# A change to a kernel

A Trainium2 kernel in raw Bass. Each change is traced through the code before it is run; then its result is given, and at the end why.

## The inputs

From the reference program:

~~~python
D_MODEL = 1024
BATCH = 1
SEQ = 256
DEPTH = 2
N_A = DEPTH // 2
N_B = DEPTH - N_A
N_DENSE = (DEPTH + 1) // 2
N_MOE = DEPTH // 2
N_MEM = 256
M_HEADS = 4
M_HEAD_DIM = 64
M_W = M_HEADS * M_HEAD_DIM
A_HEADS = 4
A_QK_DIM = 96
A_V_DIM = 192
A_CHUNK = 64
A_QK_W = A_HEADS * A_QK_DIM
A_V_W = A_HEADS * A_V_DIM
A_IN = 2 * A_QK_W + 2 * A_V_W + 2 * A_HEADS + M_W
MIX_A = A_V_W + M_W
B_HEADS = 6
Q_LORA = 384
KV_LORA = 256
QK_NOPE = 128
QK_ROPE = 64
V_HEAD = 128
B_QK_HEAD = QK_NOPE + QK_ROPE
B_IN = Q_LORA + M_W
MIX_B = B_HEADS * V_HEAD + M_W
ROPE_THETA = 10000.0
Q_BLOCK = 128
D_FF = 3584
N_EXPERTS = 8
TOP_K = 2
EPS = 1e-6
kernel_name = "yoco_mlstm_mla_memory_moe_block"
~~~

The reference program's inputs, by name, type and shape:

~~~text
x: float32 [1, 256, 1024]
mem: float32 [1, 256, 1024]
positions: int32 [1, 256]
a_norm: float32 [1, 1024]
a_w_in: float32 [1, 1024, 2568]
a_gate_bias: float32 [1, 8]
a_head_norm: float32 [1, 768]
a_w_out: float32 [1, 1024, 1024]
b_norm: float32 [1, 1024]
b_w_in: float32 [1, 1024, 640]
b_q_a_norm: float32 [1, 384]
b_w_uq: float32 [1, 384, 1152]
b_q_head_norm: float32 [1, 192]
b_w_out: float32 [1, 1024, 1024]
kv_norm: float32 [1024]
w_dkv: float32 [1024, 320]
kv_a_norm: float32 [256]
w_ukv: float32 [256, 1536]
k_head_norm: float32 [192]
mem_norm: float32 [2, 1024]
mem_w_kv: float32 [2, 1024, 512]
mem_q_norm: float32 [2, 64]
mem_k_norm: float32 [2, 64]
ffn_norm: float32 [2, 1024]
dense_w_gate_up: float32 [1, 1024, 7168]
dense_w_down: float32 [1, 3584, 1024]
moe_router: float32 [1, 1024, 8]
moe_w_gate_up: float32 [1, 8, 1024, 7168]
moe_w_down: float32 [1, 8, 3584, 1024]
~~~

## The kernel

This version passes the check below. Parts that the changes do not touch are left out, as marked.

~~~python
from contextlib import ExitStack
import numpy as np
import concourse.bass as bass
from concourse import mybir
ALU = mybir.AluOpType
ACT = mybir.ActivationFunctionType
AX = mybir.AxisListType
F32 = mybir.dt.float32
FR = mybir.dt.float32r
I32 = mybir.dt.int32
U32 = mybir.dt.uint32
P = 128
# ... lines 13 to 16 left out
CAP = 128
NEG = -float(2.0 ** 100)
ROPE_THETA = 10000.0
def build(nc, T, out):
    SEQ, D = T["x"].shape[1:]
    NT = SEQ // P
    KD = D // P
# ... lines 24 to 37 left out
    FF = T["dense_w_down"].shape[1]
# ... lines 39 to 60 left out
    FB = 2 * P
    NB = FF // FB
    PER = 3 * NB
    W = 2 * FB
    FFN = [("gu", 0, 0), ("gu", 0, 1)]
    for b in range(1, NB):
        FFN += [("gu", b, 0), ("gu", b, 1), ("dn", b - 1, 0)]
    FFN.append(("dn", NB - 1, 0))
    assert NB % 2 == 0 and PER % SLOTS == 0 and PER % CUTS == 0 and len(FFN) == PER
    EB = 4 * P
    NBE = FF // EB
    PERE = 6 * NBE
# ... lines 73 to 115 left out
    with ExitStack() as ctx:
# ... lines 117 to 119 left out
        def S(name):
            if name not in sems:
                sems[name] = ctx.enter_context(nc.semaphore(name))
            return sems[name]
        PS = ctx.enter_context(nc.psum_tensor("PS", [P, 8, 512], F32))
# ... lines 125 to 135 left out
        xT = sb("xT", [P, KD, SEQ])
# ... lines 137 to 148 left out
        before = sb("before", [P, P])
# ... lines 150 to 191 left out
        tflat = xT[:, :, :].rearrange("p a b -> p (a b)")
# ... lines 193 to 217 left out
        mPT = xT[:, :, :].rearrange("p a b -> p (a b)").rearrange("p (t h m q) -> p t h m q", t=NT, h=MH, m=2)
# ... lines 219 to 221 left out
        silE, hnE = carve(0, EB)[0:CAP], carve(NT * FB, EB)[0:CAP]
        hhiE, hloE = (h[:, :, :].rearrange("p a s -> p (a s)")[:, 0:4 * CAP].rearrange("p (c s) -> p c s", s=CAP)
# ... lines 224 to 230 left out
        kR = carve(6912, NT * BH, ROPE)
        zS = carve(7680, NT, KVL + ROPE)
        cqS = carve(8320, NT, QL)
        qR = xflat[:, 2 * D - NT * BH * ROPE:2 * D].rearrange("p (c n) -> p c n", n=ROPE)
        mqS1 = carve(9088, NT, MW)
        mqT1 = carve(9600, 2, SEQ)
        qTn = xT[:, 0:BH, :]
        tmp = xflat[:, 0:NT * BH * ROPE].rearrange("p (c n) -> p c n", n=ROPE)
        krot = rot[:, 0:2].rearrange("p a t n -> p (a t n)").rearrange("p (t n) -> p t n", t=NT)
        sqF, ksq, qsq = xflat, arena[:, 2304:2304 + NT * BH * NOPE], carve(7680, NT, BH, QKH)
        vF = mix[:, :, 0:BH * VH].rearrange("p t (h b) -> p t h b", b=VH)
        Pb = carve(5376, BH, 384)
        PT = carve(0, BH, 384)
        o = 2 * NT * FB
        Sx = carve(o, NT, CAP); o += NT * CAP
        tok_f = carve(o, NT); o += NT
        gate, gate_next = carve(o, 1)[0:CAP], carve(o + 1, 1)[0:CAP]; o += 2
        xe_ = slice(0, CAP)
        NC = PASSES * NE
        iota = carve(o, CAP); o += CAP
        iotai = arena[:, o:o + CAP].bitcast(I32); o += CAP
        m8 = carve(o, NT, 8); o += NT * 8
        idxf = carve(o, NT, 8); o += NT * 8
        idx8 = arena[:, o:o + NT * 8].bitcast(U32).rearrange("p (a b) -> p a b", a=NT); o += NT * 8
        oh1 = carve(o, NT, NE); o += NT * NE
        oh2 = carve(o, NT, NE); o += NT * NE
        picked = carve(o, NT + 1, NE); o += (NT + 1) * NE
        first_slot = carve(o, CAP); o += CAP
        key = carve(o, NT); o += NT
        ranks = carve(o, NT, NE); o += NT * NE
        hits = carve(o, 2, NT, NE); o += 2 * NT * NE
        place_at = carve(o, 3, 2 * NT); o += 6 * NT
        place_i = arena[:, o:o + 2 * NT].bitcast(I32); o += 2 * NT
        pay = carve(o, 2, NT, 3); o += 6 * NT
        raw = carve(o, 2, 3)[0:CAP]; o += 6
        count_e = carve(o, NE); o += NE
        blank = carve(o, CAP, 3)[0:NC + 1]; o += 3 * CAP
        put_next = arena[:, o:o + 1].bitcast(I32)[0:CAP]; o += 1
        gt2 = carve(o, 16); o += 16
        assert o <= 9728
        cnt_i = sb("cnt_i", [P, 1], I32)
        xg_d = nc.dram_tensor("xg", [SEQ, D], F32)
        xg = xg_d.ap()
        acc = nc.dram_tensor("acc", [SEQ + CAP, D], F32).ap()
        table_d = nc.dram_tensor("slot_table", [(NC + 1) * CAP, 3], F32).ap()
        tok_i = arena[:, o:o + NT].bitcast(I32); o += NT
        slot_tok = arena[:, o:o + 1].bitcast(I32)[0:CAP]; o += 1
        pause = arena[0:1, o:o + 1]; o += 1
        put_tok = arena[:, o:o + 1].bitcast(I32)[0:CAP]; o += 1
        pause2 = arena[0:1, o:o + 1]; o += 1
        put_at = arena[:, o:o + NT][0:CAP]; o += NT
# ... lines 282 to 287 stand in the diff
            return v.rearrange("p a (h w) -> p a h w", w=W)
        nview = {
            "mem": (memS, None, D), "x0": (xres[:, :, :], None, D),
            "mk0": (nat(kS, MD), None, MD), "mk1": (nat(kS, MD), None, MD),
            "mq0": (nat(mqS, MD), None, MD), "hm": (nat(mix[:, :, 0:avw], AV), None, AV),
            "x1": (xres[:, :, :], None, D), "x2": (xres[:, :, :], None, D),
            "ckv": (zS[:, :, 0:KVL], None, KVL), "cq": (cqS, None, QL), "mq1": (nat(mqS1, MD), None, MD),
            "kh": (kF, None, NOPE), **{f"qh{g}": (qF.rearrange("p (t h) n -> p t h n", t=NT)[:, :, 2 * g:2 * g + 2], None, QKH) for g in range(BH // 2)},
            "x3a": (xres[:, 0:1, :], None, D), "x3b": (xres[:, 1:2, :], None, D),
        }
        SUMMED = {"x1": (1, 3), "x2": (4, 6), "x3a": (7,), "x3b": (9,)}
        KEPT = {"x0": rx, "mem": rm, "x1": rx, "x2": rx, "ckv": rkv, "cq": rcq, "x3a": rx[:, 0:1], "x3b": rx[:, 1:2]}
        OWN_SUMS = ("mem", "x0", "x1", "x2", "ckv", "cq", "x3a", "x3b")
        squares_no, m = {}, 0
        for name in NORMS:
            m += name not in OWN_SUMS
            squares_no[name] = m
        def sums(name):
            return sumsq[:, nidx[name] % 2, :]
        def groups(name):
            v = nview[name][0]
            return int(np.prod(v.shape[1:-1]))
        def shaped(tile, name):
            v = nview[name][0]
            t = tile[:, 0:groups(name)]
            if len(v.shape) == 4:
                t = t.rearrange("p (a b) -> p a b", a=v.shape[1])
            return t
        def sq_of(name):
            v = nview[name][0]
            n = int(np.prod(v.shape[1:]))
            if name in ("mq0", "mk0"):
                base = tflat[:, 1024:1024 + n]
            elif name == "mq1":
                base = xflat[:, 0:n]
            else:
                at = {"hm": 5632, "mk1": 5632 + NT * avw}[name]
                base = arena[:, at:at + n]
            if len(v.shape) == 4:
                return base.rearrange("p (a b c) -> p a b c", a=v.shape[1], b=v.shape[2])
            return base.rearrange("p (a b) -> p a b", a=v.shape[1])
        def bcast(ap, n):
            return bass.AP(ap.tensor, ap.offset, [list(d) for d in ap.ap] + [[0, n]])
        gcol = {}
        at = 0
        for name, n in (("a_norm", KD), ("b_norm", KD), ("kv_norm", KD), ("mem0", KD), ("mem1", KD), ("ffn0", KD),
                        ("ffn1", KD), ("head", avw // P), ("q_a", QL // P), ("kv_a", KVL // P),
                        ("memq0", 1), ("memq1", 1), ("memk0", 1), ("memk1", 1), ("kh", 1), ("qh", 1)):
            gcol[name] = at
            at += n
        assert at == NG
# ... lines 339 to 348 left out
        def turned_hidden(b):
            return PS[:, turn_bank(b), :].rearrange("p (a s) -> p a s", a=2) if b == NB - 1 else hT
        def hidden(b):
            return (xhi[:, 0:2, :], xlo[:, 0:2, :]) if b == NB - 1 else (hhi[:, :, :], hlo[:, :, :])
        REST = range(2, NB - 2, 2)
# ... lines 354 to 393 left out
        def _(sp):
# ... lines 395 to 433 left out
            def load_expert(i, gu, dn, dn_before):
                for b in range(NBE):
# ... lines 436 to 442 left out
                    for q in range(6):
# ... lines 444 to 449 left out
                        elif b == 0:
                            fill_expert(h, gu, dn_before, NBE - 1, q)
# ... lines 452 to 469 left out
            for q in (4, 5):
# ... lines 471 to 473 left out
                fill_expert(h, None, dn_end, NBE - 1, q)
# ... lines 475 to 591 left out
        def _(act):
            def square(name):
# ... lines 594 to 596 left out
                if name not in OWN_SUMS:
                    if squares_no[name] > 1:
                        act.wait_ge(S("sums"), e)
                    nc.scalar.activation(sq_of(name), v, ACT.Square, scale=float(w) ** -0.5).then_inc(S("squares"), 1)
# ... lines 601 to 603 left out
                junk = {"mem": mflat, "x3a": mflat, "x3b": mflat[:, D:2 * D], "cq": xflat[:, 1024:2048]}.get(name, xflat)
                for g in range(groups(name)):
                    if name == "mem":
                        act.wait_ge(S(f"mem_in{g}"), 16)
                    if name == "x0":
                        act.wait_ge(S(f"x_in{g}"), 16)
                    if name in SUMMED:
                        act.wait_ge(S("x_sum"), SUMMED[name][g])
                    last = nc.scalar.activation(junk[:, g * w:(g + 1) * w], v[:, g], ACT.Square, scale=float(w) ** -0.5, accum_out=sums(name)[:, g:g + 1])
                last.then_inc(S("sums"), 1)
            def y_out():
                nc.scalar.activation(ys, PS[0:CAP, 4:6, :].rearrange("p a n -> p (a n)"), ACT.Copy, scale=gate[:, 0:1]).then_inc(S("y_out"), 1)
            def x_high(i, by_vector=False):
                if is_first(i):
                    for half, (there, done) in enumerate((("half_gathered", "half_xhi"), ("gathered", "xhi_ready"))):
                        act.wait_ge(S(there), 1)
                        nc.scalar.activation(xhi[:, half * KH:(half + 1) * KH, xe_], PS[:, 6 + half, 0:KH * CAP].rearrange("p (k n) -> p k n", n=CAP),
                                             ACT.Copy).then_inc(S(done), 1)
                    return
                act.wait_ge(S("gathered"), i + 1)
                src = xsT if by_vector else PS[:, 6:8, 0:4 * CAP].rearrange("p a (k n) -> p a k n", n=CAP)
                nc.scalar.activation(xhi[:, :, xe_], src, ACT.Copy).then_inc(S("xhi_ready"), 1)
            def hi_of(n, r=None):
                act.wait_ge(S("through"), count(r, 3, FFN0 + n - CUTS + 1))
                h = place[FFN0 + n]
                act.wait_ge(S(f"slot_full{h}"), count(r, 16, filled_at[FFN0 + n]))
                nc.scalar.activation(whi[:, (FFN0 + n) % CUTS, :], ring[:, h * SLOT:(h + 1) * SLOT], ACT.Copy).then_inc(S("highs"), 1)
            def block(b, r=None):
                for n in cut_item(b):
                    hi_of(n, r)
                act.wait_ge(S("through"), count(r, 3, FFN0 + gu_item(b) + 2))
                for t in range(NT):
                    last = nc.scalar.activation(sil[:, t], PS[:, gu_bank(b) + t, 0:FB], ACT.Silu, scale=rx[:, t:t + 1])
                last.then_inc(S("silu"), 1)
                if next_item(b) < PER:
                    hi_of(next_item(b), r)
                else:
                    front_hi(item["dkv.0"])
                act.wait_ge(S("h_turned"), count(r, 1, b + 1))
                if 0 < b < NB - 1:
                    act.wait_ge(S("through"), count(r, 3, FFN0 + dn_item(b - 1) + 1))
                nc.scalar.activation(hidden(b)[0], turned_hidden(b), ACT.Copy).then_inc(S("h_high"), 1)
            def dense():
                for b in (0, 1):
                    block(b)
                with act.Fori(0, len(REST)) as r:
                    for b in (2, 3):
                        block(b, r)
                for b in (NB - 2, NB - 1):
                    block(b)
            def expert_hi(i, b, q):
                m, h, j = expert_slot(i, b, q)
# ... lines 656 to 664 stand in the diff
                    if b == 0 and not first:
                        expert_hi(i, 0, 0)
# ... lines 667 to 673 stand in the diff
                    if b > 0 or not first:
                        expert_hi(i, b, 4)
                        expert_hi(i, b, 5)
                    else:
                        expert_hi(i, 1, 0)
                    act.wait_ge(S("through"), upto(i, PERE, NS + expert_item(i, b, 3) + 1))
                    nc.scalar.activation(silE, PS[0:CAP, expert_bank(i, b), :], ACT.Silu).then_inc(S("silu"), 1)
                    if b < NBE - 1:
                        if b > 0 or not first:
                            expert_hi(i, b + 1, 0)
                        expert_hi(i, b + 1, 1)
                if not last:
                    x_high(i + 1, by_vector=not first)
            def mem_softmax(l, bank):
                for t in range(NT):
                    act.wait_ge(S("mem_max"), NT * l + t + 1)
                    for h in range(MH):
                        c = t * MH + h
                        last = nc.scalar.activation(mP[:, t, h], PS[:, bank + 2 * t + h % 2, (h // 2) * 256:(h // 2 + 1) * 256],
                                                    ACT.Exp, bias=sbias[:, c:c + 1], scale=float(MD) ** -0.5,
                                                    accum_out=ssum[:, c:c + 1])
                    last.then_inc(S("mem_exp"), 1)
            def mem_turned(l, tb):
                for b in range(2):
                    act.wait_ge(S("mem_pt"), 4 * l + 2 * b + 1)
                    nc.scalar.activation(mPT[:, b, 0:2].rearrange("p h m q -> p (h m q)"), PS[:, tb + 2 * b, :],
                                         ACT.Copy).then_inc(S("mem_pt_even"), 1)
            def front_hi(n):
                if n >= CUTS:
                    act.wait_ge(S("through"), n - CUTS + 1)
                act.wait_ge(S(f"slot_full{place[n]}"), filled_at[n])
                for src, hi, _, gain in front_cut(n):
                    last = nc.scalar.activation(hi, src, ACT.Copy, scale=1.0 if gain is None else gain)
                last.then_inc(S("highs"), 1)
            def split_high(turned, done, gain_name, turn, bank, pair):
                act.wait_ge(S(turned), turn + 1)
                for k in (2 * pair, 2 * pair + 1):
                    s = k_gain(gain_name, k)
                    last = nc.scalar.activation(xhi[:, k, :], PS[:, bank, (k % 2) * SEQ:(k % 2 + 1) * SEQ], ACT.Copy,
                                                scale=1.0 if s is None else s)
                last.then_inc(S(done), 1)
            def memory_keys(l):
                act.wait_ge(S("through"), through(f"memkv{l}.1"))
                act.wait_ge(S("scaled"), nidx["mem"] + 1)
                for t in range(NT):
                    nc.scalar.activation(kS[:, t], PS[:, t, 0:MW], ACT.Copy, scale=rm[:, t:t + 1]).then_inc(S("kS"), 1)
                if l == 1:
                    mem_turned(0, 4)
                act.wait_ge(S("kS"), (l + 1) * NT)
                square(f"mk{l}")
            def out_gate(half):
# ... lines 725 to 730 left out
            nc.scalar.activation(table[:, :], ones[0:1, 0:1], ACT.Copy)
# ... lines 732 to 734 left out
            nc.scalar.activation(whi[:, 0, FIRST[0]], ring[:, FIRST[0]], ACT.Copy).then_inc(S("first_high"), 1)
            act.wait_ge(S(f"slot_full{place[0]}"), filled_at[0])
            nc.scalar.activation(whi[:, 0, FIRST[1]], ring[:, FIRST[1]], ACT.Copy).then_inc(S("highs"), 1)
# ... lines 738 to 744 left out
            for b in range(4):
                act.wait_ge(S("mem_t"), b + 1)
                nc.scalar.activation(memhi[:, 2 * b:2 * b + 2, :].rearrange("p a s -> p (a s)"), PS[:, b, :], ACT.Copy).then_inc(S("mem_high"), 1)
# ... lines 748 to 750 left out
            for t in range(NT):
                last = nc.scalar.activation(gS[:, t], PS[:, 4 + t, 0:2 * AH], ACT.Copy, scale=rx[:, t:t + 1])
# ... lines 753 to 755 left out
            for t in range(NT):
                last = nc.scalar.activation(mqS[:, t], PS[:, 4 + t, 2 * AH:2 * AH + MW], ACT.Copy, scale=rx[:, t:t + 1])
# ... lines 758 to 766 left out
            for t in range(NT):
                last = nc.scalar.activation(qN[:, t], PS[:, 6 + t, 0:aqw], ACT.Copy, scale=rx[:, t:t + 1])
# ... lines 769 to 776 left out
            for b in range(2):
                last = nc.scalar.activation(qT[0:AQ, 2 * b:2 * b + 2, :], PS[0:AQ, 6 + b, :].rearrange("p (h s) -> p h s", h=2), ACT.Copy)
# ... lines 779 to 825 left out
            def spread(dst, banks, w, r, sem):
                for t in range(NT):
                    last = nc.scalar.activation(dst[:, t], PS[:, banks[t], 0:w], ACT.Copy, scale=r[:, t:t + 1])
                last.then_inc(S(sem), 1)
            def latent_high(turned, done, dst, banks, gain):
                act.wait_ge(S(turned), 1)
                for k in range(dst.shape[1]):
                    last = nc.scalar.activation(dst[:, k, :], PS[:, banks[k // 2], (k % 2) * SEQ:(k % 2 + 1) * SEQ], ACT.Copy,
                                                scale=gains[:, gcol[gain] + k:gcol[gain] + k + 1])
                last.then_inc(S(done), 1)
            kF4 = kF.rearrange("p (t h) n -> p t h n", t=NT)
            qF4 = qF.rearrange("p (t h) n -> p t h n", t=NT)
            def keys_values(g, banks):
                act.wait_ge(S("through"), through(f"ukv{g}"))
                for t in range(NT):
                    src = PS[:, banks[t], :].rearrange("p (h a n) -> p h a n", h=2, a=2)
                    nc.scalar.activation(kF4[:, t, 2 * g:2 * g + 2], src[:, :, 0], ACT.Copy, scale=rkv[:, t:t + 1])
                    last = nc.scalar.activation(vF[:, t, 2 * g:2 * g + 2], src[:, :, 1], ACT.Copy, scale=rkv[:, t:t + 1])
                last.then_inc(S("kv_out"), 1)
            def queries(g, banks):
                act.wait_ge(S("through"), through(f"uq{g}"))
                for t in range(NT):
                    last = nc.scalar.activation(qF4[:, t, 2 * g:2 * g + 2], PS[:, banks[t], 0:QW].rearrange("p (h n) -> p h n", h=2), ACT.Copy,
# ... lines 849 to 853 left out
            for pair in range(4):
                act.wait_ge(S("x2_t"), pair + 1)
                nc.scalar.activation(xhi[:, 2 * pair:2 * pair + 2, :].rearrange("p a s -> p (a s)"), PS[:, pair, :], ACT.Copy).then_inc(S("x2_high"), 1)
# ... lines 857 to 902 left out
            def turned_out(u):
# ... lines 904 to 906 left out
                nc.scalar.activation(dst, PS[:, KQB[u], :].rearrange("p (h s) -> p h s", h=2), ACT.Copy,
# ... lines 908 to 920 left out
            def weights_out(u, n):
                act.wait_ge(S("att_pt"), u + 1)
                nc.scalar.activation(PT.rearrange("p a b -> p (a b)")[:, 512 * u:512 * u + n], PS[:, PTB[u], 0:n],
                                     ACT.Copy).then_inc(S("att_pt_act"), 1)
# ... lines 925 to 937 left out
            def x3_out(t, turned):
                act.wait_ge(S("x3_t"), turned)
                nc.scalar.activation(xT[:, 0:KH, t * P:(t + 1) * P], PS[:, 2 * t, :].rearrange("p (k n) -> p k n", n=P),
                                     ACT.Copy).then_inc(S("x3_even"), 1)
# ... lines 942 to 947 left out
            nc.scalar.activation(xn[:, 1], xn[:, 1], ACT.Copy, scale=rx[:, 1:2]).then_inc(S("x3_gained"), 1)
# ... lines 949 to 960 left out
            for q in (4, 5):
# ... lines 962 to 965 left out
                nc.scalar.activation(whi[:, (ECUT + m) % CUTS, :], ring[:, h * SLOT:(h + 1) * SLOT], ACT.Copy).then_inc(S("highs"), 1)
                if q == 4:
                    act.wait_ge(S("h_turned"), more * (NE * NBE) + (NE * NBE + NB))
                    nc.scalar.activation(xhi[:, 0:4, xe_], PS[:, 3, 0:4 * CAP].rearrange("p (c s) -> p c s", c=4), ACT.Copy).then_inc(S("h_high"), 1)
            for half in range(2):
                act.wait_ge(S("y_last"), half + 1)
                nc.scalar.activation(ys[:, half * HD:(half + 1) * HD], PS[0:CAP, 4 + half, :], ACT.Copy, scale=gate[:, 0:1]).then_inc(S("y_half"), 1)
        @block.tensor
        def _(pe):
# ... lines 975 to 1211 left out
            def three(out_, xh, xl, wh, wl, first, last):
                mm(out_, lhsT=xh, rhs=wh, start=first, stop=False)
                mm(out_, lhsT=xh, rhs=wl, start=False, stop=False)
                return mm(out_, lhsT=xl, rhs=wh, start=False, stop=last)
            def gate_up(b, r=None):
                if b > 1:
                    pe.wait_ge(S("h_ready"), count(r, 1, b))
# ... lines 1219 to 1244 left out
            def down(b, r=None, tiles=range(NT)):
# ... lines 1246 to 1249 left out
                if b == NB - 1:
# ... lines 1251 to 1259 left out
                for kk in range(2):
                    for t in tiles:
                        for hh in range(2):
                            c0, x_ = kk * D + hh * HD, slice(t * P, (t + 1) * P)
                            last = three(PS[:, 4 + 2 * t + hh, :], hhi[:, kk, x_], hlo[:, kk, x_], whi[:, j, c0:c0 + HD],
                                         wlo[:, j, c0:c0 + HD], b == 0 and kk == 0, b == NB - 1 and kk == 1)
                if NT - 1 in tiles:
                    last.then_inc(S("through"), 1)
            def turn_hidden(b, r=None):
                pe.wait_ge(S("h_ready"), count(r, 1, b + 1))
                for kk in range(2):
                    for t in range(NT):
                        last = tr(PS[:, turn_bank(b), kk * SEQ + t * P:kk * SEQ + (t + 1) * P], hn[:, t, kk * P:(kk + 1) * P])
                last.then_inc(S("h_turned"), 1)
# ... lines 1274 to 1281 left out
            gate_up(NB - 2)
            down(NB - 3)
            gate_up(NB - 1)
            down(NB - 2, tiles=(0,))
            turn_hidden(NB - 1)
            down(NB - 2, tiles=(1,))
            down(NB - 1)
# ... lines 1289 to 1412 left out
            def route(t, half, between=None):
                pe.wait_ge(S("x3_odd" if half else "x3_even"), t + 1)
                for k in range(half * KH, (half + 1) * KH):
                    if between and k == half * KH + KH // 2:
                        between()
                    last = mm(PS[:, 4 + t, 0:P], lhsT=xT[:, k, t * P:(t + 1) * P], rhs=over(router[:, k, :], P // NE),
# ... lines 1419 to 1460 left out
            def expert_cut(i, b, q, j, parts):
                m = expert_item(i, b, q)
                first = is_first(i)
                if first and b == 0 and q == 2:
                    pe.wait_ge(S("xlo_ready"), 1)
                if b == 0 and q == 0:
                    pe.wait_ge(S("half_xhi") if first else S("xhi_ready"), 1 if first else i + 1)
# ... lines 1468 to 1473 left out
                    pe.wait_ge(S("half_xlo") if first else S("xlo_ready"), 1 if first else i + 1)
                    for out_, xh, xl, c0, begin, end in parts:
                        last = mm(out_, lhsT=xl, rhs=whi[:, j, c0:c0 + HD], start=False, stop=end)
                    last.then_inc(S("through"), 1)
                    return
                pe.wait_ge(S("highs"), upto(i, PERE, ECUT + m + 1))
                for out_, xh, xl, c0, begin, end in parts:
                    mm(out_, lhsT=xh, rhs=whi[:, j, c0:c0 + HD], start=begin, stop=False)
                    mm(out_, lhsT=xl, rhs=whi[:, j, c0:c0 + HD], start=False, stop=False)
                pe.wait_ge(S("lows"), upto(i, PERE, ECUT + m + 1))
                for out_, xh, xl, c0, begin, end in parts:
                    last = mm(out_, lhsT=xh, rhs=wlo[:, j, c0:c0 + HD], start=False, stop=end)
                last.then_inc(S("through"), 1)
            def expert_gate_up(i, b, between=None):
                for q in range(4):
                    if q == 1 and between:
                        between()
                    _, _, j = expert_slot(i, b, q)
                    expert_cut(i, b, q, j, [
                        (PS[0:CAP, expert_bank(i, b) + g, :], xhi[:, 2 * q + kk, xe_], xlo[:, 2 * q + kk, xe_], kk * D + g * EB, q == 0 and kk == 0,
                         q == 3 and kk == 1) for kk in range(2) for g in range(2)])
            def expert_down(i, b, f, between=None):
                for q in (4, 5):
                    if q == 5 and between:
                        between()
                    _, _, j = expert_slot(i, b, q)
                    expert_cut(i, b, q, j, [
                        (PS[0:CAP, 4 + hh, :], hhiE[:, 2 * (q - 4) + kk, :], hloE[:, 2 * (q - 4) + kk, :], kk * D + hh * HD,
                         f == 0 and q == 4 and kk == 0, f == NBE - 1 and q == 5 and kk == 1) for kk in range(2) for hh in range(2)])
            def turn_expert(n):
                pe.wait_ge(S("h_ready"), n)
                for c in range(4):
                    last = tr(PS[:, 3, c * CAP:(c + 1) * CAP], hnE[:, c * P:(c + 1) * P])
                last.then_inc(S("h_turned"), 1)
            def turn_rows():
                for k in range(KD):
                    last = tr(PS[:, 6 + k // 4, (k % 4) * CAP:(k % 4 + 1) * CAP], xs[:, k * P:(k + 1) * P])
                last.then_inc(S("gathered"), 1)
            def expert(i, last=False):
                first = is_first(i)
                for b in range(NBE):
                    expert_gate_up(i, b, (lambda: turn_expert(NB + 1)) if first and b == 1 else None)
                    if b == 6 and first:
                        pe.wait_ge(S("rows_in"), i * 16 + 16)
                        turn_rows()
                    if b > 0:
                        if not first and b == 1:
                            pe.wait_ge(S("y_out"), i)
                        pe.wait_ge(S("h_low"), i * NBE + (NB + b))
                        if last and b == NBE - 1:
                            expert_down(i, b, b - 1, between=lambda: turn_expert(i * NBE + (NB + NBE)))
                            continue
                        expert_down(i, b, b - 1)
# ... lines 1527 to 1534 stand in the diff
            expert(more * NE + (NE - 1), last=True)
            pe.wait_ge(S("h_low"), more * (NE * NBE) + (NE * NBE + NB))
            for q, halves in ((4, (0, 1)), (5, (0,)), (5, (1,))):
                pe.wait_ge(S("lows"), more * (NE * PERE) + (NE * PERE + ECUT + q - 5))
                j = (ECUT + q - 6) % CUTS
                for hh in halves:
                    for kk in range(2):
                        c, c0 = 2 * (q - 4) + kk, kk * D + hh * HD
                        y_last = three(PS[0:CAP, 4 + hh, :], xhi[:, c, xe_], xlo[:, c, xe_], whi[:, j, c0:c0 + HD], wlo[:, j, c0:c0 + HD],
                                       False, c == 3)
                if q == 5:
                    y_last.then_inc(S("y_last"), 1)
            pe.wait_ge(S("dispatch"), 4)
            for n, (half, t) in enumerate(PLACED):
                pe.wait_ge(S("y_half"), half + 1)
                mm(PS[:, (6, 7, 0, 1)[n], :], lhsT=Sx[0:CAP, t, :], rhs=ys[:, half * HD:(half + 1) * HD], start=True, stop=True).then_inc(S("y_last"), 1)
        @block.vector
        def _(dve):
            v = nc.vector
            chain = [0]
            def then(ins):
                chain[0] += 1
                ins.then_inc(S("dve_step"), 1)
                dve.wait_ge(S("dve_step"), chain[0])
            def norm(name, meanwhile=None):
                e, (src, dst, w), g = nidx[name], nview[name], groups(name)
                dst = src if dst is None else dst
                if name not in OWN_SUMS:
                    dve.wait_ge(S("squares"), squares_no[name])
                    v.tensor_reduce(shaped(sums(name), name), sq_of(name), AX.X, ALU.add).then_inc(S("sums"), 1)
                if meanwhile:
                    meanwhile()
                dve.wait_ge(S("rstds"), e + 1)
                if name in KEPT:
                    v.tensor_copy(KEPT[name][:, :], rstd[:, e % 2, 0:g]).then_inc(S("scaled"), 1)
                    return
                last = v.tensor_tensor(dst, src, bcast(shaped(rstd[:, e % 2, :], name), w), ALU.mult)
                last.then_inc(S("scaled"), 1)
            def lo_of(n, r=None):
                dve.wait_ge(S("highs"), count(r, 3, FFN0 + n + 1))
                h, j = place[FFN0 + n], (FFN0 + n) % CUTS
                v.tensor_tensor(wlo[:, j, :], ring[:, h * SLOT:(h + 1) * SLOT], whi[:, j, :].bitcast(F32),
                                ALU.subtract).then_inc(S("lows"), 1)
            def block(b, r=None):
                for n in cut_item(b):
                    lo_of(n, r)
                dve.wait_ge(S("silu"), count(r, 1, b + 1))
                for t in range(NT):
                    last = v.scalar_tensor_tensor(out=hn[:, t], in0=PS[:, gu_bank(b) + t, FB:2 * FB], scalar=rx[:, t:t + 1], in1=sil[:, t],
                                                  op0=ALU.mult, op1=ALU.mult)
                last.then_inc(S("h_ready"), 1)
                if b < NB - 1:
                    dve.wait_ge(S("h_ready"), count(r, 1, b + 1))
                    for i in range(4):
                        for j in range(4):
                            rows_, cols_ = slice(32 * i, 32 * i + 32), slice(32 * j, 32 * j + 32)
                            last = v.transpose(hT[cols_].rearrange("p kk (t q s) -> p t kk q s", t=NT, q=4)[:, :, :, i, :],
                                               hn[rows_].rearrange("p t (kk q f) -> p t kk q f", kk=2, q=4)[:, :, :, j, :])
                    last.then_inc(S("h_turned"), 1)
                if next_item(b) < PER:
                    lo_of(next_item(b), r)
                else:
                    front_lo(item["dkv.0"])
                dve.wait_ge(S("h_high"), count(r, 1, b + 1))
                v.tensor_tensor(hidden(b)[1], turned_hidden(b), hidden(b)[0].bitcast(F32),
                                ALU.subtract).then_inc(S("h_low"), 1)
            def dense(spare):
                for b in (0, 1):
                    block(b)
                with dve.Fori(0, len(REST)) as r:
                    for b in (2, 3):
                        block(b, r)
                block(NB - 2)
                spare()
                block(NB - 1)
            def expert_lo(i, b, q):
                m, h, j = expert_slot(i, b, q)
# ... lines 1612 to 1620 stand in the diff
                then(v.tensor_scalar(gt2[:, 4:6], gt2[:, 2:4], 1.0, None, ALU.add))
                then(v.reciprocal(gt2[:, 6:8], gt2[:, 4:6]))
                then(v.tensor_tensor(gt2[:, 8:10], gt2[:, 6:8], gt2[:, 2:4], ALU.mult))
                ends = [list(d) for d in ranks.ap]
                both = bass.AP(oh1.tensor, oh1.offset, ends[:1] + [[NT * NE, 2], [NE, NT], [1, NE]])
                then(v.tensor_tensor(hits, both, bass.AP(ranks.tensor, ranks.offset, ends[:1] + [[0, 2], [NE, NT], [1, NE]]), ALU.mult))
                then(v.tensor_reduce(place_at[:, 0].rearrange("p (c t) -> p c t", c=2), hits, AX.X, ALU.add))
                then(v.tensor_scalar(place_at[:, 1], place_at[:, 0], float(CAP), float((NE - 1) * CAP), ALU.is_ge, ALU.mult))
                then(v.tensor_tensor(place_at[:, 2], place_at[:, 0], place_at[:, 1], ALU.add))
                then(v.scalar_tensor_tensor(out=place_at[:, 1].rearrange("p (c t) -> p c t", c=2), in0=bass.AP(idxf.tensor, idxf.offset, ends[:1] + [[1, 2], [NE, NT]]),
                                            scalar=float(CAP), in1=place_at[:, 2].rearrange("p (c t) -> p c t", c=2), op0=ALU.mult, op1=ALU.add))
                then(v.tensor_copy(place_i, place_at[:, 1]))
                v.tensor_copy(pay[:, :, :, 0], gt2[:, 6:10].rearrange("p (c t) -> p c t", c=2))
                for w in (1, 2):
                    last = v.tensor_copy(pay[:, :, :, w], over(tok_f, 2))
                last.then_inc(S("gates"), 1)
            def next_dispatch(i, last):
                if isinstance(i, int):
                    dve.wait_ge(S("raw_in"), 32)
                    then(v.tensor_copy(gate, raw[:, 0, 0:1]))
                    then(v.tensor_copy(put_tok, raw[:, 0, 2:3]))
                    return
                dve.wait_ge(S("putting"), i)
                dve.wait_ge(S("scattered"), i * 16)
                then(v.tensor_copy(gate, gate_next))
                then(v.tensor_copy(put_tok, put_next))
                if last:
                    for t in range(NT):
                        part = v.tensor_scalar(put_at[:, t:t + 1], put_next, float(t * P), None, ALU.subtract)
                    part.then_inc(S("dispatch"), 1)
                    dve.wait_ge(S("dispatch"), 3)
# ... lines 1652 to 1657 stand in the diff
                v.tensor_copy(put_next, raw[:, 1, 2:3])
                v.tensor_copy(slot_tok, raw[:, 1, 1:2]).then_inc(S("slots"), 1)
            def turn_rows(squares):
                for n in squares:
                    (r, c), last = divmod(n, 4), n == 15
                    done = v.transpose(xsT[32 * c:32 * c + 32].rearrange("p k (q s) -> p k q s", q=4)[:, :, r, :],
                                       xs[32 * r:32 * r + 32].rearrange("p (k q f) -> p k q f", k=KD, q=4)[:, :, c, :])
                if last:
                    done.then_inc(S("gathered"), 1)
            def gathered(i, by_vector=False):
                if is_first(i):
                    for half, (there, done) in enumerate((("half_xhi", "half_xlo"), ("xhi_ready", "xlo_ready"))):
                        dve.wait_ge(S(there), 1)
                        ks = slice(half * KH, (half + 1) * KH)
                        v.tensor_tensor(xlo[:, ks, xe_], PS[:, 6 + half, 0:KH * CAP].rearrange("p (k n) -> p k n", n=CAP),
                                        xhi[:, ks, xe_].bitcast(F32), ALU.subtract).then_inc(S(done), 1)
                    return
                dve.wait_ge(S("xhi_ready"), i + 1)
                src = xsT if by_vector else PS[:, 6:8, 0:4 * CAP].rearrange("p a (k n) -> p a k n", n=CAP)
                v.tensor_tensor(xlo[:, :, xe_], src, xhi[:, :, xe_].bitcast(F32), ALU.subtract).then_inc(S("xlo_ready"), 1)
            def expert(i, last=False):
                first = is_first(i)
                for b in range(NBE):
                    if b == 0 and not first:
                        expert_lo(i, 0, 0)
# ... lines 1683 to 1689 stand in the diff
                        next_slots(i)
                    if b > 0 or not first:
                        expert_lo(i, b, 4)
                        expert_lo(i, b, 5)
                    else:
                        expert_lo(i, 1, 0)
                    dve.wait_ge(S("silu"), i * NBE + (NB + b + 1))
                    v.tensor_tensor(hnE, PS[0:CAP, expert_bank(i, b) + 1, :], silE, ALU.mult).then_inc(S("h_ready"), 1)
                    if first and b == 2:
                        gates()
                    if b == (6 if first else 4 if last else 1):
                        next_dispatch(i, last)
# ... lines 1702 to 1709 stand in the diff
                            dve.wait_ge(S("rows_in"), i * 16 + 16)
                        turn_rows(range(4 * (b - 2), 4 * (b - 1)))
                if not last:
                    gathered(i + 1, by_vector=not first)
            def sum_half(t, half):
                xv = xres[:, t, half * HD:(half + 1) * HD]
                v.tensor_tensor(xv, PS[:, 4 + 2 * t + half, :], xv, ALU.add).then_inc(S("x_sum"), 1)
            def sum_tile(t):
                xv = xres[:, t].rearrange("p (a b) -> p a b", a=2)
                v.tensor_tensor(xv, PS[:, 4 + 2 * t:6 + 2 * t, :], xv, ALU.add).then_inc(S("x_sum"), 1)
            def mem_max(l, bank):
                for t in range(NT):
                    dve.wait_ge(S("mem_scores"), NT * l + t + 1)
                    src, tile = PS[:, bank + 2 * t:bank + 2 * t + 2, :].rearrange("p par (pair m) -> p pair par m", pair=2), slice(t * MH, (t + 1) * MH)
                    then(v.tensor_reduce(smax[:, tile].rearrange("p (a b) -> p a b", a=2), src, AX.X, ALU.max))
                    v.tensor_scalar(sbias[:, tile], smax[:, tile], -float(MD) ** -0.5, None, ALU.mult).then_inc(S("mem_max"), 1)
            def mem_turned(l, tb):
                for b in range(2):
                    dve.wait_ge(S("mem_pt"), 4 * l + 2 * b + 2)
                    v.tensor_copy(mPT[:, b, 2:4].rearrange("p h m q -> p (h m q)"), PS[:, tb + 2 * b + 1, :]).then_inc(S("mem_pt_odd"), 1)
            def mem_out(l, bank):
                dve.wait_ge(S("mem_exp"), NT * (l + 1))
                then(v.reciprocal(srec[:, 0:8], ssum[:, 0:8]))
                dve.wait_ge(S("mem_out"), l + 1)
                v.tensor_tensor(nat(mix[:, :, D - MW:D], MD), PS[:, bank, :].rearrange("p (t h n) -> p t h n", t=NT, h=MH),
                                bcast(srec[:, 0:8].rearrange("p (a b) -> p a b", a=NT), MD), ALU.mult).then_inc(S("mixed"), 1)
            def front_lo(n):
                dve.wait_ge(S("highs"), n + 1)
                for src, hi, lo, gain in front_cut(n):
                    if gain is None:
                        last = v.tensor_tensor(lo, src, hi.bitcast(F32), ALU.subtract)
                    else:
                        last = v.scalar_tensor_tensor(out=lo, in0=src, scalar=gain, in1=hi.bitcast(F32), op0=ALU.mult, op1=ALU.subtract)
                last.then_inc(S("lows"), 1)
            def split_low(highs, done, gain_name, turn, bank, pair):
                dve.wait_ge(S(highs), turn + 1)
                for k in (2 * pair, 2 * pair + 1):
                    s, src = k_gain(gain_name, k), PS[:, bank, (k % 2) * SEQ:(k % 2 + 1) * SEQ]
                    if s is None:
                        last = v.tensor_tensor(xlo[:, k, :], src, xhi[:, k, :].bitcast(F32), ALU.subtract)
                    else:
                        last = v.scalar_tensor_tensor(out=xlo[:, k, :], in0=src, scalar=s, in1=xhi[:, k, :].bitcast(F32),
                                                      op0=ALU.mult, op1=ALU.subtract)
                last.then_inc(S(done), 1)
            def values_out(half, banks):
                dve.wait_ge(S("through"), through(f"v{half}.1"))
                for t in range(NT):
                    last = v.tensor_scalar(v1[:, t, 2 * half:2 * half + 2, 0:AV], PS[:, banks[t], 0:hv].rearrange("p (h n) -> p h n", h=2),
                                           rx[:, t:t + 1], None, ALU.mult)
                last.then_inc(S("v_out"), 1)
            def memory_values(l):
# ... lines 1761 to 1782 left out
            for part, (there, done) in enumerate((("first_high", "first_low"), ("highs", "lows"))):
                dve.wait_ge(S(there), 1)
                v.tensor_tensor(wlo[:, 0, FIRST[part]], ring[:, FIRST[part]], whi[:, 0, FIRST[part]].bitcast(F32), ALU.subtract).then_inc(S(done), 1)
# ... lines 1786 to 1934 left out
            def latent_low(highs, done, dst, hi, banks, gain):
# ... lines 1936 to 1940 left out
                last.then_inc(S(done), 1)
# ... lines 1942 to 2075 left out
            def x3_out(t, turned):
                dve.wait_ge(S("x3_t"), turned)
                v.tensor_copy(xT[:, KH:KD, t * P:(t + 1) * P], PS[:, 2 * t + 1, :].rearrange("p (k n) -> p k n", n=P)).then_inc(S("x3_odd"), 1)
# ... lines 2079 to 2138 left out
            for q in (4, 5):
# ... lines 2140 to 2144 left out
                if q == 4:
                    dve.wait_ge(S("h_high"), more * (NE * NBE) + (NE * NBE + NB))
# ... lines 2147 to 2171 left out
~~~

## The check

Each version is built for the chip and then run in the instruction-level simulator with its race detector on. The run must end, and the outputs must be finite and agree with the reference within bounds. A version can fail by a data race, a semaphore race, a deadlock, NaN or inf, wrong values, a read of memory that it has not written, or a refusal by the build. The simulator fills memory that was never written with NaN and refuses most reads of bytes that still belong to an earlier tile.

## Change 1, to the kernel above

~~~diff
--- before.py
+++ after.py
@@ -282,6 +282,7 @@
         pause3 = arena[0:1, o:o + 1]; o += 1
         xs, ys = xn[0:CAP, 0], xn[0:CAP, 1]
         xsT = xT[:, :, 0:CAP]
+        hnT = xT[:, 0:4, CAP:2 * CAP]
         NORMS = ["x0", "mem", "mq0", "mk0", "hm", "mk1", "x1", "x2", "ckv", "cq", "mq1", "kh", "qh0", "qh1", "qh2", "x3a", "x3b"]
         nidx = {n: i for i, n in enumerate(NORMS)}
         def nat(v, W):
@@ -656,9 +657,10 @@
                 act.wait_ge(S("through"), upto(i, PERE, NS + m - CUTS + 1))
                 act.wait_ge(S(f"slot_full{h}"), upto(i, EXPERT_FILLS, BASE_FILLS[h] + 32 * (m // SLOTS + 1)))
                 nc.scalar.activation(whi[:, j, :], ring[:, h * SLOT:(h + 1) * SLOT], ACT.Copy).then_inc(S("highs"), 1)
-            def hidden_high(n):
+            def hidden_high(n, by_vector=False):
                 act.wait_ge(S("h_turned"), n)
-                nc.scalar.activation(hhiE, PS[:, 3, 0:4 * CAP].rearrange("p (c s) -> p c s", c=4), ACT.Copy).then_inc(S("h_high"), 1)
+                src = hnT if by_vector else PS[:, 3, 0:4 * CAP].rearrange("p (c s) -> p c s", c=4)
+                nc.scalar.activation(hhiE, src, ACT.Copy).then_inc(S("h_high"), 1)
             def expert(i, last=False):
                 first = is_first(i)
                 for b in range(NBE):
@@ -667,7 +669,7 @@
                         expert_hi(i, 0, 1)
                     if b > 0 or not first:
                         expert_hi(i, b, 2)
-                        hidden_high(i * NBE + (NB + b))
+                        hidden_high(i * NBE + (NB + b), by_vector=b == 1 and not first)
                     if b == 1 and not first:
                         y_out()
                     expert_hi(i, b, 3)
@@ -1527,8 +1529,10 @@
                     elif not first:
                         pe.wait_ge(S("h_low"), i * NBE + NB)
                         expert_down(i, 0, NBE - 1)
-                    if b > 0 or not first:
+                    if b > 0:
                         turn_expert(i * NBE + (NB + b + 1))
+                    elif not first:
+                        pe.wait_ge(S("h_ready"), i * NBE + (NB + 1))
             expert(0)
             with pe.Fori(1, more * NE + (NE - 1)) as i:
                 expert(i)
@@ -1612,9 +1616,10 @@
                 dve.wait_ge(S("highs"), upto(i, PERE, ECUT + m + 1))
                 v.tensor_tensor(wlo[:, j, :], ring[:, h * SLOT:(h + 1) * SLOT], whi[:, j, :].bitcast(F32),
                                 ALU.subtract).then_inc(S("lows"), 1)
-            def hidden_low(n):
+            def hidden_low(n, by_vector=False):
                 dve.wait_ge(S("h_high"), n)
-                v.tensor_tensor(hloE, PS[:, 3, 0:4 * CAP].rearrange("p (c s) -> p c s", c=4), hhiE.bitcast(F32),
+                src = hnT if by_vector else PS[:, 3, 0:4 * CAP].rearrange("p (c s) -> p c s", c=4)
+                v.tensor_tensor(hloE, src, hhiE.bitcast(F32),
                                 ALU.subtract).then_inc(S("h_low"), 1)
             def gates():
                 dve.wait_ge(S("gate2_exp"), 1)
@@ -1652,6 +1657,13 @@
                     for t in range(NT):
                         part = v.tensor_scalar(Sx[:, t], iota, put_at[:, t:t + 1], None, ALU.is_equal)
                     part.then_inc(S("dispatch"), 1)
+            def turn_hidden(squares):
+                for n in squares:
+                    (r, c), last = divmod(n, 4), n == 15
+                    done = v.transpose(hnT[32 * c:32 * c + 32].rearrange("p k (q s) -> p k q s", q=4)[:, :, r, :],
+                                       hnE[32 * r:32 * r + 32].rearrange("p (k q f) -> p k q f", k=4, q=4)[:, :, c, :])
+                if last:
+                    done.then_inc(S("h_turned"), 1)
             def next_slots(i):
                 dve.wait_ge(S("raw_in"), i * 16 + 32)
                 v.tensor_copy(gate_next, raw[:, 1, 0:1])
@@ -1683,7 +1695,7 @@
                         expert_lo(i, 0, 1)
                     if b > 0 or not first:
                         expert_lo(i, b, 2)
-                        hidden_low(i * NBE + (NB + b))
+                        hidden_low(i * NBE + (NB + b), by_vector=b == 1 and not first)
                     expert_lo(i, b, 3)
                     if b == 2 and not first and not last:
                         dve.wait_ge(S("fetching"), i)
@@ -1702,8 +1714,13 @@
                     if b == 5 and first:
                         next_slots(i)
                     if b < NBE - 1:
+                        if b == 0 and not first:
+                            dve.wait_ge(S("h_ready"), i * NBE + (NB + 1))
+                            turn_hidden(range(0, 8))
                         if b > 0 or not first:
                             expert_lo(i, b + 1, 0)
+                        if b == 0 and not first:
+                            turn_hidden(range(8, 16))
                         expert_lo(i, b + 1, 1)
                     if 1 < b < 6 and not first and not last:
                         if b == 2:
~~~

### Trace

1. Hunks in order.
- Layout: `hnT = xT[:, 0:4, CAP:2 * CAP]`, a new SBUF name.
- ACT: `hidden_high` gets `by_vector`, reading `hnT` instead of PSUM bank 3. It is true at `b == 1 and not first`.
- PE: for b=0 of a non-first expert, `turn_expert` is replaced by a wait on `h_ready`.
- DVE: `hidden_low` gets the same switch; `turn_hidden` is new, with 16 squares and one `h_turned` increment.
- DVE: `turn_hidden(range(0, 8))` runs before `expert_lo(i, 1, 0)` and `turn_hidden(range(8, 16))` after it.

2. Shapes. `xT` is [128, 8, 256], CAP=128, so `hnT` is [128, 4, 128], chunks 0..3, columns 128..255. `hnE` is `carve(NT * FB, EB)[0:CAP]`, [128, 512]. Square n=(r,c) takes rows 32r of `hnE`, viewed (k 4, q 4, f 32) at q=c, shape [32,4,32]. It goes to partitions 32c of `hnT`, viewed (k 4, q 4, s 32) at q=r, shape [32,4,32]. Per block, hnT[32c+f, k, 32r+s] = hnE[32r+s, 128k+32c+f]. The PE form, `tr(PS[:, 3, c * CAP:...], hnE[:, c * P:...])`, has the same layout. n=0: r=0,c=0; n=7: r=1,c=3; n=15: r=3,c=3. All 16 squares are covered, and both halves precede the increment, which sits on n=15 only. In `range(0, 8)` `last` ends False, so nothing is incremented.

3. Operand legality. Each transpose has one SBUF input and an SBUF output, which the Trainium skill's VectorE page gives as a 32×32 block operation. `hidden_low` now has two SBUF inputs, `hnT` and `hhiE`, both starting at partition 0, so the different-quadrant hang condition does not arise. Both have shape [128,4,128].

4. Who else uses `xT` in columns 128..255? `xsT` is columns 0..127 of every chunk, disjoint from `hnT`. `route` reads columns 128..255 for t=1, but its results feed the router values DVE processes before dispatch, long before expert 1. `mPT`, `qTn` and the `sq_of` views belong to the earlier layers. Some tail lines are not printed, but the last `hnT` read is at b=1 of the last expert. No overlap is visible.

5. Counts on `h_turned`. NBE = 3584/512 = 7, NB = 14. For expert 1: the b=0 product has number 7+14+1 = 22. Formerly `turn_expert(22)` made increment 22; now DVE makes it. ACT at b=1 calls `hidden_high(1*7 + 14 + 1)` = 22, by vector. At b=2 it asks for 23, made by PE's `turn_expert(7+14+2)`, from bank 3. For expert 0, b=1 uses `turn_expert(NB + 1)` into bank 3 and `first` keeps `by_vector` False. For the last expert (i = more*NE+NE-1) b=1 is again by vector, and b=6 keeps its `between` turn. A middle expert has one increment per b: 7. The totals agree.

6. Two engines now increment `h_turned`: can increments 21, 22 and 23 swap? Increment 21 is PE's, from expert 0's b=6. ACT waits for 21 at b=0, increments `h_high`, and DVE waits `h_high` 21 in `hidden_low` before reaching `turn_hidden`. So 22 follows 21. Increment 23 needs `h_ready` 23, which DVE makes after `silu` of b=1, which ACT issues after its wait for 22. The order is forced.

7. Read after write of `hnE` on DVE. The product increments `h_ready` (22), and `dve.wait_ge(S("h_ready"), i * NBE + (NB + 1))` = 22 stands before the first square. The next write of `hnE`, at b=1, follows `hidden_low` 22, which waits `h_high` 22, hence `h_turned` 22 and the last square.

8. Rewriting `hnT`. Its readers in expert i are ACT (b=1, completion in `h_high`) and DVE (b=1). DVE waits that `h_high` and then runs its own read. Expert i+1's squares come later still.

9. Does the removed PE turn carry another order? It followed `expert_down(i, 0, NBE - 1)` on PE, so `h_turned` 22 used to prove that the down matmuls had finished reading `hhiE` and `hloE`. Now ACT's write of `hhiE` at b=1 depends on DVE alone for that wait. Could it overrun PE's items 4 and 5?

10. On ACT, `expert_hi(i, 1, 2)` stands immediately before `hidden_high`. It waits `through` to `NS + m - CUTS + 1`. With six items per block, gate-up q0..3 then down q4,5, item (1,2) is item 8 relative to the expert's first. The wait means item 8-CUTS is complete. The down items are 4 and 5, so CUTS of 2 or 3 covers item 5, whose `then_inc` is on its last matmul. The value of CUTS is on a line left out. `PER % CUTS == 0` with PER=42 allows 2, 3, 6 or 7. Each cut costs 2048 floats in `whi` and again in `wlo`, 16 KiB per partition; six would take 96 KiB beside the ring, a 38 KiB arena and the 8 KiB tensors. Two or three is far more plausible. `hloE` follows `h_high`, so the same wait covers it.

11. Bank 3: the next PE write, at b=1 in `turn_expert(23)`, waits `h_ready` 23, after DVE's b=0 read of it and after ACT's via `h_high`. The replacement PE wait keeps the `h_ready` 22 edge, so gate-up at b=1 and the later bank reuse retain their order against DVE's product.

12. Deadlock? DVE's squares need `h_ready` 22, already its own. The second half follows `expert_lo(i,1,0)`, needing the `highs` item ACT issues after `silu` without needing `h_turned` 22. ACT at `expert_hi(i,1,2)` needs PE items up to 5 or 6; those need `h_low` 21, and the cuts (1,0) and their lows, all earlier on ACT and DVE. PE's new wait needs the product, which needs `silu` and gate-up item 3, already done. No cycle appears.

13. Weighing. Layout, counts, both increment orders and buffer reuse close. The riskiest access is ACT's write of `hhiE` at b=1, against PE's down matmuls; `act.wait_ge(S("through"), upto(i, PERE, NS + m - CUTS + 1))` closes it for CUTS up to 3. A pass is forecast, with the unseen CUTS as the remaining risk of a data race.

Verdict before the run: it passes the check (chance of passing: 87 in 100).

### Result

The version passed the check.

## Why change 1 passed

A near version failed with a data race:

~~~text
PsumBankConflict: PSUM bank conflict (core 0): PE WRITE(PS) and the earlier DVE READ(PS) both use PSUM bank 1, partitions 0-31, and nothing orders them: the earlier instruction is DVE instruction #676 and engine PE is only synchronized with DVE instructions through #675.
Prior Instruction I-8435 : DVE TensorTensor wait:S[silu]>=R[DVE_tmp_8432] out=[dt.float32@arena_set+512:[[10112, 128], [1, 512]]] in=[dt.float32@PS_set+512:[[4096, 128], [1, 512]], dt.float32@arena_set:[[10112, 128], [1, 512]]] op=AluOpType.mult  update:S[h_ready]++1
[cut]
~~~

From that version to this one:

~~~diff
--- before.py
+++ after.py
@@ -1532,4 +1532,6 @@
                     if b > 0:
                         turn_expert(i * NBE + (NB + b + 1))
+                    elif not first:
+                        pe.wait_ge(S("h_ready"), i * NBE + (NB + 1))
             expert(0)
             with pe.Fori(1, more * NE + (NE - 1)) as i:
~~~

The easiest place to break was a PE wait hidden inside the removed call. `turn_expert` did more than turn. Its `pe.wait_ge(S("h_ready"), n)` held PE behind the DVE product, which reads `PS[0:CAP, expert_bank(i, b) + 1, :]`.

Without it, PE goes on to gate-up of b=1. The first matmuls of a cut wait for `highs`, which ACT can raise after `silu` without the product. The `lows` wait comes only after those matmuls. PE's next `h_low` wait that covers the product follows that gate-up.

The near version lacks exactly `elif not first: pe.wait_ge(S("h_ready"), i * NBE + (NB + 1))`. Its message shows DVE #676, the multiply reading `PS_set+512` (bank 1) with `update:S[h_ready]++1`, against a PE write to bank 1 while PE is synchronized only through #675. The PE instruction is not named. It is inferred to be a gate-up matmul of b=1: the down matmuls write banks 4 and 5, and the next turn waits for a later `h_ready`. `expert_bank` itself is not printed.

The restored wait asks for 22 in expert 1, which is the product's own increment. The deciding rule is in the message and in the Trainium skill's PSUM page: two engines on one bank and quadrant must be ordered.

On a chip. No chip run of this version is shown, and a pass in the simulator leaves that open.

The trace in hindsight. The forecast was right. Step 11 decided it: the replacement wait "keeps the h_ready 22 edge", so gate-up at b=1 stays behind the product. Step 13 instead ranked the `hhiE` write as riskiest, while the near run failed on the bank edge.

Step 10 is false twice. "PER % CUTS == 0 with PER=42 allows 2, 3, 6 or 7" omits 1, 14, 21 and 42. "a 38 KiB arena" should be 10112 floats per partition, 39.5 KiB, by the message.

Step 10 also guessed CUTS, and steps 4 and 10 rested on left-out lines. The pass settles, for the simulator, the doubts over `hhiE`, over `xT` reuse and over deadlock.

To carry over. When a PE turn is moved to another engine, list the waits inside the removed call and check that each still orders PE's next write to a PSUM bank after the other engine's read of it, including matmuls issued before a later wait in the same cut.
